# A change to a kernel

A Trainium2 kernel in raw Bass. Each change is traced through the code before it is run; then its result is given, and at the end why.

## The inputs

From the reference program:

~~~python
D_MODEL = 1024
BATCH = 1
SEQ = 1024
DEPTH = 2
NORM_EPS = 1e-6
D_FF = 4 * D_MODEL
QBLK = 128
NEG_INF = -1e30
FORCE_SCORE = 1e4
NUM_BUCKETS = 32
MAX_DISTANCE = 1024
LRU_WIDTH = D_MODEL // 2
LRU_BLOCKS = 8
LRU_BLOCK_DIM = LRU_WIDTH // LRU_BLOCKS
CONV_WIDTH = 4
LRU_C = 8.0
MLA_HEADS = 8
MLA_NOPE = 64
MLA_ROPE = 32
MLA_QK = MLA_NOPE + MLA_ROPE
MLA_V = 64
MLA_Q_RANK = 384
MLA_KV_RANK = 256
ROPE_THETA = 10000.0
HY_SPLITS = (LRU_WIDTH, LRU_WIDTH, MLA_Q_RANK, MLA_KV_RANK, MLA_ROPE)
HY_IN = sum(HY_SPLITS)
HY_OUT = LRU_WIDTH + MLA_HEADS * MLA_V
NSA_HEADS = 16
NSA_GROUPS = 2
NSA_HPG = NSA_HEADS // NSA_GROUPS
NSA_DK = 64
NSA_DV = 64
NSA_KV = NSA_GROUPS * NSA_DK
CMP_BLOCK = 32
CMP_STRIDE = 16
CMP_HIDDEN = 256
SLC_BLOCK = 64
SLC_TOPN = 8
WINDOW = 512
NSA_SPLITS = (NSA_HEADS * NSA_DK,) + (NSA_KV,) * 6 + (3 * NSA_HEADS,)
NSA_IN = sum(NSA_SPLITS)
NSA_OUT = NSA_HEADS * NSA_DV
N_EVEN = (DEPTH + 1) // 2
N_ODD = DEPTH // 2
~~~

The reference program's inputs, by name, type and shape:

~~~text
x: float32 [1, 1024, 1024]
rel_bias: float32 [32, 16]
norm_mix: float32 [2, 1024]
norm_mlp: float32 [2, 1024]
mlp_w1: float32 [2, 1024, 4096]
mlp_w2: float32 [2, 4096, 1024]
hy_w_in: float32 [1, 1024, 1696]
lru_conv_w: float32 [1, 4, 512]
lru_conv_b: float32 [1, 512]
lru_wa: float32 [1, 8, 64, 64]
lru_ba: float32 [1, 8, 64]
lru_wx: float32 [1, 8, 64, 64]
lru_bx: float32 [1, 8, 64]
lru_lambda: float32 [1, 512]
mla_q_norm: float32 [1, 384]
mla_kv_norm: float32 [1, 256]
mla_w_uq: float32 [1, 384, 768]
mla_w_ukv: float32 [1, 256, 1024]
mla_qn_q: float32 [1, 96]
mla_qn_k: float32 [1, 96]
hy_w_out: float32 [1, 1024, 1024]
nsa_w_in: float32 [1, 1024, 1840]
nsa_cmp_pos_k: float32 [1, 32, 64]
nsa_cmp_w1_k: float32 [1, 2048, 256]
nsa_cmp_w2_k: float32 [1, 256, 64]
nsa_cmp_pos_v: float32 [1, 32, 64]
nsa_cmp_w1_v: float32 [1, 2048, 256]
nsa_cmp_w2_v: float32 [1, 256, 64]
nsa_q_norm: float32 [1, 64]
nsa_k_norm: float32 [1, 3, 64]
nsa_w_out: float32 [1, 1024, 1024]
~~~

## The kernel

This version passes the check below. Parts that the changes do not touch are left out, as marked.

~~~python
from contextlib import ExitStack
import concourse.bass as bass
from concourse import mybir
F32 = mybir.dt.float32
F32R = mybir.dt.float32r
ALU = mybir.AluOpType
ACT = mybir.ActivationFunctionType
AX = mybir.AxisListType.X
P = 128
S = 1024
D = 1024
NT = S // P
# ... lines 13 to 24 left out
MH, MQK, MNOPE, MV = 8, 96, 64, 64
NH, NG, HPG, DK = 16, 2, 8, 64
NCMP = 63
# ... lines 28 to 33 left out
RW = (WB + 1) * P
# ... lines 35 to 62 left out
G_GQC, G_GKC = 297, 298
N_PRM = 299
def build_program(nc, xT, pieces, cst, sel, prm, gatew, relx, onehot, w1c, w2c, blkind, out):
    ctx = ExitStack()
    with ctx:
# ... lines 68 to 73 left out
        def at(name, word, shape, dt=F32):
# ... lines 75 to 79 left out
        ps = ctx.enter_context(nc.psum_tensor("ps", [P, 8, HALF], F32))
# ... lines 81 to 105 left out
        gains = small("gains", 4)
# ... lines 107 to 178 left out
        ZQ = at("ZQ", A0, [P, NT, NH * DK])
# ... lines 180 to 193 left out
        CK2 = at("CK2", A0 + 12672, [P, NG, DK], F32R)
        CKS = at("CKS", A0 + 12800, [P, NG, DK], F32R)
# ... lines 196 to 201 left out
        QHH = at("QHH", B0 + 6144, [P, 2, S], F32R)
        QLM = at("QLM", B0 + 8192, [P, 2, S], F32R)
        RSB = at("RSB", B0 + 10240, [P, 2, S])
# ... lines 205 to 207 left out
        RWB = at("RWB", B0 + 12288, [P, 4, RW])
# ... lines 209 to 216 left out
        STQ = at("STQ", G0, [P, 2, NT, 2, DK])
# ... lines 218 to 220 left out
        q_gain8 = sm[:, 28:29]
# ... lines 222 to 228 left out
        qh_d = dram("qh_d", [NH, DK, S])
        ql_d = dram("ql_d", [NH, DK, S])
# ... lines 231 to 284 left out
        q_hi = Again(m_lo, 5)
# ... lines 286 to 296 left out
        c_tp, c_mm, c_gelu, c_out, c_sm, c_sd, c_gate = (
            sem("cmp_" + x) for x in "TP mm gelu out small sd gate".split())
        gd_in = sem("gains_in")
        k_sc, k_tr, k_hi, k_lo, k_cp, k_zero = (sem("nsa_k_" + x) for x in "scaled tr hi lo copied zero".split())
        q_zero = sem("q_rows_zero")
        cb_in = sem("cb_in")
        t_st, t_tr, t_hi, t_lo = (sem("q_" + x) for x in "staged T hi lo".split())
        t_sv = [sem("q_saved0"), sem("q_saved1")]
        e_qk, e_add, e_max, e_sub, e_exp, e_norm, e_acc, e_gated, e_tp, e_tpev, e_pv, e_o = (
            sem("c_" + x) for x in "qk add max sub exp norm acc gated tp tpev pv o".split())
        i_tp, i_tpev, i_mm, i_dve, i_mtr, i_mtrev, i_sv = (
            sem("imp_" + x) for x in "tp tpev mm dve mtr mtrev saved".split())
# ... lines 309 to 408 left out
        SEL, WIN = 0, 1
# ... lines 410 to 429 left out
        def turned_q(rows):
            t = ps[0:rows, 0, P - 1:P]
            return bass.AP(t.tensor, t.offset, [list(t.ap[0]), [P, NT], [-1, P]])
# ... lines 433 to 552 left out
        def mlp_act(act, layer):
# ... lines 554 to 564 left out
            def comb_high(j):
# ... lines 566 to 571 left out
                A(SH[j][:] if j < 3 else U_hi[:, 0:4, T1], src, ACT.Copy).then_inc(s_shi.sem, 1)
            def unit_high(n, i):
# ... lines 574 to 580 left out
                A(ring(RH[i], n), src, ACT.Copy).then_inc(u_hi.sem, 1)
            def put_aside(u, j):
# ... lines 583 to 586 left out
                A((CX, CW, CY)[j][:], ps[:, U_BANKS[u % 2][(0, 2, 0)[j]], :], ACT.Copy).then_inc(f_copy.sem, 1)
# ... lines 588 to 595 left out
            def sub_high(q, i):
# ... lines 597 to 603 left out
                A(sub_tile(q % 3, i)[0], sub_raw(q, i), ACT.Copy).then_inc(q_hi.sem, 1)
# ... lines 605 to 642 left out
            for j in range(2):
                act.wait_ge(*p_in.at(64 * (L + 1)))
                A(U_hi[:, 4 * j:4 * j + 4, T1], U_raw[:, 4 * j:4 * j + 4, T1], ACT.Copy).then_inc(split_hi, 1)
            for s in range(2):
                act.wait_ge(*f_dn.at(14 * (14 * L + 13) + (8, 14)[s]))
                for m in range(4):
                    A(hid_hi[s][:, m, :], PHR[s][:, m, :], ACT.Copy).then_inc(hh, 1)
        def mlp_dve(dve, sum_first, norm_steps, layer):
# ... lines 651 to 661 left out
            def comb_low(j):
# ... lines 663 to 665 left out
                V_.tensor_tensor(lo, src, hi.bitcast(F32), ALU.subtract).then_inc(s_slo.sem, 1)
            def unit_low(n, i):
# ... lines 668 to 672 left out
                V_.tensor_tensor(ring(RL[i], n), src, ring(RH[i], n).bitcast(F32),
                                 ALU.subtract).then_inc(u_lod.sem, 1)
# ... lines 675 to 686 left out
            def hidden_sums(u):
# ... lines 688 to 692 left out
                V_.tensor_tensor(t[4], t[0], H21[:], ALU.subtract).then_inc(f_hid.sem, 1)
                dve.wait_ge(*f_hid.at(10 * gu + 7))
                V_.tensor_tensor(t[2], t[1], t[0], ALU.subtract).then_inc(f_hid.sem, 1)
                dve.wait_ge(*f_hid.at(10 * gu + 9))
                V_.tensor_tensor(t[5], t[3], t[2], ALU.subtract).then_inc(f_hid.sem, 1)
            def sub_low(q, i):
                dve.wait_ge(*q_hi.at(sub_no(L, q, i)))
                hi, lo = sub_tile(q % 3, i)
                V_.tensor_tensor(lo, sub_raw(q, i), hi.bitcast(F32), ALU.subtract).then_inc(q_lo.sem, 1)
# ... lines 702 to 814 left out
        def mlp_pool(pool, split_one, layer):
            G_ = nc.gpsimd
            L = layer
            def unit_sums(n):
# ... lines 819 to 822 left out
                G_.tensor_tensor(ring(RT[1], n), R[B12], R[B11], ALU.subtract).then_inc(u_add.sem, 1)
                pool.wait_ge(*u_add.at(4 * w + 1))
                G_.tensor_tensor(R[B12], R[B22], R[B12], ALU.subtract).then_inc(u_add.sem, 1)
# ... lines 826 to 830 left out
                G_.tensor_tensor(R[B11], R[B21], ring(RT[2], n), ALU.subtract).then_inc(u_add.sem, 1)
# ... lines 832 to 842 left out
            for j in range(2):
                pool.wait_ge(split_hi, p0 + 2 + j + 4)
                G_.tensor_tensor(U_lo[:, 4 * j:4 * j + 4, T1], U_raw[:, 4 * j:4 * j + 4, T1],
                                 U_hi[:, 4 * j:4 * j + 4, T1].bitcast(F32), ALU.subtract).then_inc(ready, 1)
# ... lines 847 to 957 left out
        def _(sp):
# ... lines 959 to 964 left out
            for p, piece in enumerate((0, 1, 4, 5, 6, 2, 3, 7, 8, 9, 10, 11)):
                if p >= 4:
                    sp.wait_ge(used, p - 3)
                if p == 1:
# ... lines 969 to 976 left out
                    nc.sync.dma_start(gains[0:DK, :], prm[0:DK, G_Q1:G_Q1 + 4]).then_inc(gd_in, 16)
                    nc.sync.dma_start(gains[DK:P, :], prm[0:DK, G_Q1:G_Q1 + 4]).then_inc(gd_in, 16)
# ... lines 979 to 1003 left out
            for kv in range(2):
                for g in range(NG):
                    rows = slice(DK * g, DK * (g + 1))
                    j = 2 * (1 - kv) + g
                    nc.sync.dma_start(T4[0:DK, j, :], KCV[rows, kv, :]).then_inc(t4_in, 16)
                    nc.sync.dma_start(T4[DK:P, j, 0:S - 1], KCV[rows, kv, 1:S]).then_inc(t4_in, 16)
# ... lines 1010 to 1034 left out
            def load_q(hd):
# ... lines 1036 to 1038 left out
                nc.sync.dma_start(high(hd)[0:DK].bitcast(F32), qh_d[hd]).then_inc(a_in[k], 16)
                nc.sync.dma_start(high(hd)[DK:P].bitcast(F32), qh_d[hd]).then_inc(a_in[k], 16)
                nc.sync.dma_start(low_mask(hd)[0:DK].bitcast(F32), ql_d[hd]).then_inc(a_in[k], 16)
                nc.sync.dma_start(low_mask(hd)[DK:DK + NSEL].bitcast(F32), mk_d[hd // HPG]).then_inc(a_in[k], 16)
            def save_mask(g):
                sp.wait_ge(i_mtrev, g + 1)
                nc.sync.dma_start(mk_d[g], MT16[g][:]).then_inc(i_sv, 16)
# ... lines 1046 to 1055 stand in the diff
                    for k in range(2):
                        sp.wait_ge(t_sv[k], 32 * 6)
                    sp.wait_ge(k_zero, 2)
                    load_q(0)
                    load_q(1)
# ... lines 1061 to 1066 stand in the diff
            load_bias(2)
            load_bias(3)
            save_mask(1)
# ... lines 1070 to 1081 left out
        def _(pool):
# ... lines 1083 to 1089 left out
            def split_low(t, p):
                k = p % 4
                pool.wait_ge(split_hi, t * 4 + (p + 4))
                for j in range(4):
                    x = slice(j * HALF, (j + 1) * HALF)
                    last = nc.gpsimd.tensor_tensor(W_lo[:, k, x], W_raw[:, k, x], W_hi[:, k, x].bitcast(F32), ALU.subtract)
# ... lines 1096 to 1118 left out
            for k in range(4):
                cols = slice(k * HALF, (k + 1) * HALF)
                nc.gpsimd.tensor_copy(W_hi[:, 0, cols], W_raw[:, 0, cols]).then_inc(split_hi, 1)
                pool.wait_ge(split_hi, k + 1)
                m = nc.gpsimd.tensor_tensor(W_lo[:, 0, cols], W_raw[:, 0, cols], W_hi[:, 0, cols].bitcast(F32), ALU.subtract)
# ... lines 1124 to 1149 left out
            for t in range(0, NT, 4):
                k = K[:, t:t + 4, :, 0:MNOPE].rearrange("p t h d -> p (t h) d")
                nc.gpsimd.tensor_tensor(k, k, rs[:, 64 + 8 * t:96 + 8 * t].unsqueeze(2).to_broadcast([P, 4 * MH, MNOPE]),
                                        ALU.mult).then_inc(k_nrm, 1)
            for U in range(M_ALL):
# ... lines 1155 to 1161 left out
                if U == 4 * NT + 1:
                    pool.wait_ge(split_hi, P_OUT0 + 4)
                    nc.gpsimd.tensor_tensor(W_lo[:, P_OUT0 % 4, :], W_raw[:, P_OUT0 % 4, :], W_hi0[:].bitcast(F32), ALU.subtract
# ... lines 1165 to 1175 left out
            split_one(P_OUT0 + 3)
            split_one(P_MLP0)
            split_one(P_MLP0 + 1)
# ... lines 1179 to 1192 stand in the diff
            stage_q(0)
            stage_q(1)
            for n in range(8):
                j, g, half = n // 4, n // 2 % 2, n % 2
                cols = slice(half * HALF, (half + 1) * HALF)
                hi, stack = ((KS2, KSS), (KW2, KWS))[j]
                if n == 4:
                    pool.wait_ge(c_mm, 2)
                    nc.gpsimd.memset(CKS[:].bitcast(F32), 0.0).then_inc(zeroed, 1)
                    nc.gpsimd.memset(CK2[:].bitcast(F32), 0.0).then_inc(zeroed, 1)
                    pool.wait_ge(zeroed, 3)
                    nc.gpsimd.memset(QLM2[DK:P].bitcast(F32), 0.0).then_inc(k_zero, 1)
                pool.wait_ge(k_hi, n + 1)
                nc.gpsimd.tensor_copy(stack[0:DK, g, cols], hi[0:DK, g, cols].bitcast(F32)).then_inc(k_cp, 1)
            pool.wait_ge(k_lo, 8)
# ... lines 1208 to 1216 stand in the diff
                p = PC[hd % 5][:]
                nc.gpsimd.tensor_tensor(p, p, cmax(hd).unsqueeze(2).to_broadcast([P, NT, NCMP]), ALU.subtract).then_inc(e_sub, 1)
            def add_up(hd):
# ... lines 1220 to 1226 left out
            def gate_p(hd):
                pool.wait_ge(e_acc, hd + 1)
                p = PC[hd % 5][:]
                nc.gpsimd.tensor_tensor(p, p, GATE[:, ::-1, hd * 3:hd * 3 + 1].to_broadcast([P, NT, NCMP]), ALU.mult
# ... lines 1231 to 1243 stand in the diff
                pool.wait_ge(x_ri, U // 2 + 1)
                nc.gpsimd.tensor_scalar(p, p, rinv[:, c:c + 1], GATE[:, i, hd * 3 + 1 + br:hd * 3 + 2 + br],
                                        ALU.mult, ALU.mult).then_inc(x_nm, 1)
# ... lines 1247 to 1266 left out
        def _(pe):
            mm = nc.tensor.matmul
# ... lines 1269 to 1279 left out
            def mm3(o, a_hi, a_lo, b_hi, b_lo, first, last, again=False):
                m = mm(o, a_hi, b_hi, start=first, stop=False, skip_group_check=again)
# ... lines 1282 to 1284 left out
                mm(o, a_hi, b_lo, start=False, stop=False, skip_group_check=again)
                return mm(o, a_lo, b_hi, start=False, stop=last, skip_group_check=again)
            def sum_squares(k, half):
# ... lines 1288 to 1291 left out
                for t in range(4):
                    m = mm(ps[:, 3 if k == 2 else 6, t:t + 1], NA[k == 2][:, t * P:(t + 1) * P], ones[:, 0:1], start=True, stop=True)
                m.then_inc(n_ssq, 1)
            def spread(k, half):
# ... lines 1296 to 1299 left out
                for t in range(4):
                    m = mm(ps[:, 3 if k == 2 else 7, t * P:(t + 1) * P], ones[:], ND[k == 2][:, t, :], start=True, stop=True)
# ... lines 1302 to 1320 left out
            def z0_unit(n):
                cols = slice(n % 2 * HALF, (n % 2 + 1) * HALF)
                def operands(kc):
                    w = slice(kc * COLS + n // 2 * P, kc * COLS + (n // 2 + 1) * P)
# ... lines 1325 to 1332 left out
            for t in range(NT):
                m = mm(ps[:, 5, t:t + 1], xacc[:, t * P:(t + 1) * P], ones[:, 0:1], start=True, stop=True)
            m.then_inc(n_ssq, 1)
            n_tab = ES_N + EW_N
            def table(j):
                if j < 4:
                    c0, c1 = j * HALF, min(n_tab, (j + 1) * HALF)
                    o, rows = ps[0:NH, 4 + j % 2, 0:c1 - c0], oh[:, c0:c1]
                else:
                    a0, a1 = 6 * (j - 4), min(16, 6 * (j - 3))
                    o = ps[0:NH, 4 + j % 2, 0:70 * (a1 - a0)].rearrange("p (a b) -> p a b", b=70)
                    rows = oh[:, n_tab:n_tab + 1120].rearrange("p (b a) -> p a b", a=16)[:, a0:a1, :]
# ... lines 1345 to 1348 left out
                mm(o, rel[:], rows, start=True, stop=True).then_inc(b_ready, 1)
# ... lines 1350 to 1529 left out
            def out_proj(p0, k, low0):
                def unit_(n, kc):
                    c, cols = n % 8, slice(n // 8 * HALF, (n // 8 + 1) * HALF)
                    w = slice(kc * COLS + c % 2 * P, kc * COLS + (c % 2 + 1) * P)
# ... lines 1534 to 1602 left out
            def compress(kv):
                pe.wait_ge(w_in, 32 * (kv + 1))
                pe.wait_ge(c_tp, 2 * kv + 2)
                for c in range(16):
                    for j in range(2):
                        m = mm(ps[:, 2 * kv + j, 0:NG * NCMP].rearrange("p (g n) -> p g n", g=NG),
                               W1C[2 * kv + c // 8][:, c % 8, j * P:(j + 1) * P], TP[:, :, c, :], start=c == 0, stop=c == 15)
                m.then_inc(c_mm, 1)
            def turn_k(n):
# ... lines 1612 to 1615 left out
                    pe.wait_ge(k_lo, n - 3)
                for t in range(4):
                    for e in range(2):
# ... lines 1619 to 1631 stand in the diff
            compress(0)
            for n in range(4):
                turn_k(n)
# ... lines 1635 to 1638 left out
            turn_q(0)
            pe.wait_ge(c_gelu, 4)
            pe.wait_ge(w_in, 80)
            for u in range(4):
                for k in range(2):
                    m = mm(ps[0:NCMP, 3, u * DK:(u + 1) * DK], HCT[:, u, k, :], W2C[:, u // 2, k, :],
# ... lines 1645 to 1654 left out
            for g in range(NG):
                m = nc.tensor.transpose(ps[:, 6, g * DK:g * DK + NCMP], CKD[:, g].rearrange("p a d -> p (a d)"),
                                        ident[0:NCMP, 0:NCMP])
            m.then_inc(k_tr, 1)
            pe.wait_ge(k_hi, 8)
# ... lines 1660 to 1678 stand in the diff
                if hd:
                    pe.wait_ge(e_tpev, hd)
                if hd >= HPG:
# ... lines 1682 to 1684 left out
                for t in range(NT):
                    m = nc.tensor.transpose(ps[0:NCMP, 4 + t // 4, t % 4 * P:t % 4 * P + P], PC[hd % 5][:, NT - 1 - t, :], ident)
                m.then_inc(e_tp, 1)
            def cmp_weigh(pair):
# ... lines 1689 to 1695 left out
                for half in range(2):
                    for e in range(2):
                        m = mm(ps[DK * e:DK * (e + 1), 6 + half, :], CV[:, 2 * pair // HPG, :],
                               PTC[e][:, half * HALF:(half + 1) * HALF], start=True, stop=True)
                m.then_inc(e_pv, 1)
            def imp_turn(g):
                pe.wait_ge(e_acc, HPG * (g + 1))
                pe.wait_ge(e_tpev, NH - 1 if g else HPG)
                for t in range(NT):
                    m = nc.tensor.transpose(ps[0:NCMP, 4 + t // 4, t % 4 * P:t % 4 * P + P], PACC[:, g, NT - 1 - t, :], ident)
                m.then_inc(i_tp, 1)
            def imp_sum(g):
                pe.wait_ge(i_tpev, g + 1)
                pe.wait_ge(e_o, NH - 2 if g else HPG)
                for t in range(NT):
                    m = mm(ps[:, 7, t * NSEL:(t + 1) * NSEL], PAT[:, t * P:(t + 1) * P], cs[0:NCMP, C_OV:C_OV + NSEL],
# ... lines 1712 to 1722 left out
            def scores(U):
# ... lines 1724 to 1734 left out
                for c0, c1 in ((at_, min(HALF, end)), (HALF, end)):
# ... lines 1736 to 1739 left out
                    mm(o, high(hd)[:, i * P:(i + 1) * P], stack[:, g, k0 * P + c:k0 * P + c + w], start=True, stop=False)
                    m = mm(o, low_mask(hd)[:, i * P:(i + 1) * P], second[:, g, k0 * P + c:k0 * P + c + w], start=False, stop=True)
                m.then_inc(x_qk, 1)
# ... lines 1743 to 1750 stand in the diff
                    cmp_weigh((n - 5) // 2)
                if n == NH + 2:
                    imp_sum(1)
# ... lines 1754 to 1777 left out
            def weigh_p(s):
# ... lines 1779 to 1785 left out
                for kb in range(nb):
                    for e in range(2):
                        m = mm(ps[DK * e:DK * (e + 1), 6 + i // 4, i % 4 * P:i % 4 * P + P],
# ... lines 1789 to 1807 left out
        def _(act):
# ... lines 1809 to 1826 left out
            def normed(k, half):
                q, cols = index(k, half), slice(half * HALF, (half + 1) * HALF)
                act.wait_ge(n_ms, q + 1)
                A(msq[:, 8 + 4 * half:12 + 4 * half], msq[:, 4 * half:4 * half + 4], ACT.Sqrt).then_inc(n_sd, 1)
                for c in range(KC):
                    act.wait_ge(n_uf, KC * (q - 1) + c + 1)
                    A(U_hi[:, c, cols], NU[1][:, c % 2, :] if k == 2 else H[:, c, cols], ACT.Copy).then_inc(n_hi, 1)
# ... lines 1834 to 1846 left out
            A(sm[:, 4:8], sm[:, 0:4], ACT.Exp, scale=-1.0).then_inc(sp_act, 1)
            for c in range(KC):
# ... lines 1849 to 1851 left out
                A(U_hi[:, c, :], H[:, c, :], ACT.Copy, scale=pr[:, G_MIX0 + c:G_MIX0 + c + 1]).then_inc(n_hi, 1)
# ... lines 1853 to 1859 left out
            for t in range(NT):
                A(xdiag[:, t, :], ident, ACT.Copy, scale=xr1[:, t:t + 1]).then_inc(n_dg, 1)
            def table_out(j):
# ... lines 1863 to 1865 left out
                A(esb[:, c0:c1], ps[0:NH, 4 + j % 2, 0:c1 - c0], ACT.Copy).then_inc(b_evac, 1)
# ... lines 1867 to 1869 left out
            A(xrs[:], bank(6, 2), ACT.Copy).then_inc(x_rows, 1)
# ... lines 1871 to 1876 left out
            def z0_out(c):
                for half in range(2):
# ... lines 1879 to 1882 left out
                    if c < 9:
                        z = qlat[:, c - 4, cols] if c < 7 else kvlat[:, c - 7, cols]
                        A(z, src, ACT.Copy).then_inc(z_evac, 1)
# ... lines 1886 to 1893 left out
                    elif c == 9:
                        A(krope[:, cols], ps[0:ROPE, n % 4, :], ACT.Copy).then_inc(z_evac, 1)
                    else:
                        if c == 13:
                            act.wait_ge(m_ssq, 2)
                        A(xg[:, c - 10, cols], src, ACT.Copy).then_inc(z_evac, 1)
# ... lines 1900 to 1913 left out
            def decay(c):
                act.wait_ge(sp_dve, SP_COUNT)
                act.wait_ge(l_sig, 2 * c + 1)
                A(lr[:, c, :], LA[c % 2][:], ACT.Tanh, scale=sm[:, 20 + c:21 + c]).then_inc(l_tanh, 1)
                act.wait_ge(l_tanh, c + 1)
                A(LA[c % 2][:], LA[c % 2][:], ACT.Exp, scale=sm[:, 24 + c:25 + c]).then_inc(l_exp, 1)
# ... lines 1920 to 1939 left out
            A(bank(6, 2), xrs[:], ACT.Copy).then_inc(x_rows, 1)
# ... lines 1941 to 1944 left out
            for c in range(KVC):
                act.wait_ge(m_g, c + 1)
                A(kvl_hi[:, c, :], kvlat[:, c, :], ACT.Copy).then_inc(m_hi, 1)
# ... lines 1948 to 1954 left out
            for c in range(QRC):
                act.wait_ge(m_g, KVC + c + 1)
                A(ql_hi[:, c, :], qlat[:, c, :], ACT.Copy).then_inc(m_hi, 1)
            act.wait_ge(m_rs, 1)
            for t in range(NT):
# ... lines 1960 to 1963 left out
                A(hsq[:, t % 2, :], bank(b), ACT.Square, scale=rsd[:, 8 + t:9 + t]).then_inc(h_sq, 1)
                A(K[:, t, :, 0:MNOPE], bank(b).rearrange("p (h d) -> p h d", h=MH), ACT.Copy,
                  scale=rsd[:, 8 + t:9 + t]).then_inc(m_upev, 1)
                act.wait_ge(m_up, 2 * t + 2)
                A(V[:, t, :], bank(b + 1), ACT.Copy, scale=rsd[:, 8 + t:9 + t]).then_inc(m_upev, 1)
            act.wait_ge(l_done, LC)
            def query_square(j, t):
                n = 2 * NT + NT * j + t
                act.wait_ge(h_red, n - NT - 1)
                if j == 0:
                    A(hsq[:, t % 2, 0:384], ps[:, (n + 4) % 8, 0:384], ACT.Square, scale=rsd[:, t:t + 1]).then_inc(h_sq, 1)
# ... lines 1975 to 1977 left out
            def query_out(j, t):
# ... lines 1979 to 1981 left out
                A(Q[:, t, 4 * j:4 * j + 4, :], ps[:, b, 0:384].rearrange("p (h d) -> p h d", h=4), ACT.Copy,
                  scale=rsd[:, t:t + 1]).then_inc(m_upev, 1)
# ... lines 1984 to 1997 left out
            def m_head(pair, j):
                x, half, n = j // 2, j % 2, M_NO["head", pair, j]
                act.wait_ge(a_t, n + 1)
                A(QK[pair % 2][0:MQK, x, half * HALF:(half + 1) * HALF], ps[0:MQK, 4 + n % 2, :], ACT.Copy,
                  scale=pr[0:MQK, G_GQC + x // 2:G_GQC + x // 2 + 1]).then_inc(a_cpa, 1)
# ... lines 2003 to 2007 left out
            def m_copy(U):
                if U >= 4:
                    act.wait_ge(a_pv, U // 2 - 1)
                for j, k0, k1 in m_halves(U):
                    n = M_NO["prob", U, j]
                    act.wait_ge(a_t, n + 1)
                    A(MT[U % 4][:, k0 * P:k1 * P], ps[:, 4 + n % 2, 0:(k1 - k0) * P], ACT.Copy).then_inc(a_cpa, 1)
            def m_out(pair):
                act.wait_ge(a_pv, NT * (pair + 1))
                A(MIX[:, pair, 0:HALF], ps[:, 6, :], ACT.Copy).then_inc(a_ev, 1)
            def mix_high(c):
                if c >= 4:
                    act.wait_ge(a_ev, 2 * (c - 4) + 2)
                A(U_hi[:, c, :], lr[:, c, :] if c < 4 else MIX[:, c - 4, :], ACT.Copy).then_inc(x_hi, 1)
# ... lines 2022 to 2065 left out
            for p in (P_IN1, P_IN1 + 2, P_KC1, P_KV1, P_GATE1):
                for t in range(4 if p == P_KC1 else 2 if p == P_GATE1 else NT):
                    act.wait_ge(z_ready, n + 1 + Z0)
                    b = Z1_BANKS[n % 7]
                    if p < P_KC1:
# ... lines 2071 to 2074 left out
                        A(ZQ[:, t, c0:c0 + HALF], bank(b), ACT.Copy).then_inc(z_evac, 1)
                    elif p == P_KC1:
                        A(KCV[:, t // 2, t % 2 * HALF:(t % 2 + 1) * HALF], ps[:, b, :], ACT.Copy).then_inc(z_evac, 1)
                    elif p == P_KV1:
# ... lines 2079 to 2082 left out
                        for i in range(2):
                            j = 2 * first[i]
                            m = A(KV[:, t, j:j + 2].rearrange("p j g d -> p (j g d)"), ps[:, b, i * COLS:(i + 1) * COLS], ACT.Copy)
# ... lines 2086 to 2098 left out
            def hidden_c(kv):
                act.wait_ge(c_mm, kv + 1)
                for j in range(2):
                    A(HCT[:, 2 * kv:2 * kv + 2, j, :], ps[:, 2 * kv + j, 0:NG * NCMP].rearrange("p (g n) -> p g n", g=NG),
                      ACT.Gelu_apprx_tanh).then_inc(c_gelu, 1)
            hidden_c(0)
            for n in range(8):
                j, g, half = n // 4, n // 2 % 2, n % 2
                if n == 4:
                    hidden_c(1)
# ... lines 2109 to 2120 stand in the diff
            act.wait_ge(k_tr, 9)
            act.wait_ge(zeroed, 3)
            A(CK2[:, :, 0:NCMP], ps[:, 6, 0:P].rearrange("p (g n) -> p g n", g=NG)[:, :, 0:NCMP], ACT.Copy,
              scale=gains[:, 1:2]).then_inc(k_hi, 1)
            def cmp_turned(hd):
                act.wait_ge(e_tp, hd + 1)
                if hd >= 2:
                    act.wait_ge(e_pv, hd // 2)
# ... lines 2129 to 2135 stand in the diff
                act.wait_ge(i_tp, g + 1)
                if g:
                    act.wait_ge(i_mm, g)
                A(PAT[:], bank(4, 2)[0:NCMP, :], ACT.Copy).then_inc(i_tpev, 1)
            def mask_turned(g):
                act.wait_ge(i_mtr, g + 1)
                A(MT16[g][:], bank(4 + 2 * g, 2)[0:NSEL, :], ACT.Copy).then_inc(i_mtrev, 1)
            def expo(U):
# ... lines 2144 to 2146 left out
                A(p, p, ACT.Exp, bias=nmx[:, U % 16:U % 16 + 1], scale=-1.0, accum_out=sums[:, U % 32:U % 32 + 1]
                  ).then_inc(x_exp, 1)
            def cmp_exp(hd):
                p = PC[hd % 5]
                if max_on_pool(hd):
                    act.wait_ge(e_sub, (hd + 1) // 2)
                    A(p[:], p[:], ACT.Exp, scale=-1.0).then_inc(e_exp, 1)
                else:
                    act.wait_ge(e_max, hd + 1)
                    for t in range(NT):
# ... lines 2157 to 2164 stand in the diff
                    cmp_turned(n - 3)
                if n >= 5 and n % 2:
                    cmp_out((n - 5) // 2)
# ... lines 2168 to 2175 left out
            def copy_p(U):
                if U >= 4:
                    act.wait_ge(x_pv, U // 2 - 1)
                for n, k0, k1 in chunk_list(U):
                    act.wait_ge(x_t, n + 1)
                    A(PT[U % 4][:, k0 * P:k1 * P], ps[:, 4 + n % 2, 0:(k1 - k0) * P], ACT.Copy).then_inc(x_cpa, 1)
# ... lines 2182 to 2193 left out
            for c in range(KC):
                act.wait_ge(x_ev, 2 * c + 2)
                A(U_hi[:, c, :].rearrange("p (t n) -> p t n", t=NT), mixed(c), ACT.Copy).then_inc(x_hi, 1)
# ... lines 2197 to 2201 left out
            for half in range(2):
                for dc in range(KC):
                    act.wait_ge(dn_free, 4 + 8 * (2 * MLP_UNITS - 2 + half) + dc + 1)
                    cols = slice(half * HALF, (half + 1) * HALF)
# ... lines 2206 to 2208 left out
        def _(dve):
# ... lines 2210 to 2225 left out
            def diagonals(k, half):
# ... lines 2227 to 2232 left out
                V_.tensor_tensor(ND[k == 2][:], ident.unsqueeze(1).to_broadcast([P, 4, P]),
                                 rsd[:, 4 * half:4 * half + 4].unsqueeze(2).to_broadcast([P, 4, P]), ALU.mult).then_inc(n_dg, 4)
            def low(k, half, c):
                q, cols = index(k, half), slice(half * HALF, (half + 1) * HALF)
                dve.wait_ge(n_hi, KC * q + c + 1)
                V_.tensor_tensor(U_lo[:, c, cols], NU[1][:, c % 2, :] if k == 2 else H[:, c, cols], U_hi[:, c, cols].bitcast(F32),
                                 ALU.subtract).then_inc(n_lo, 1)
            def scaled(k, half, g0, c):
                q, cols = index(k, half), slice(half * HALF, (half + 1) * HALF)
# ... lines 2242 to 2322 left out
            for c in range(KC):
                dve.wait_ge(n_hi, c + 1)
                V_.scalar_tensor_tensor(U_lo[:, c, :], H[:, c, :], pr[:, G_MIX0 + c:G_MIX0 + c + 1],
                                        U_hi[:, c, :].bitcast(F32), ALU.mult, ALU.subtract).then_inc(n_lo, 1)
# ... lines 2327 to 2422 left out
            V_.tensor_tensor(kr[:], ps[:, 5, 0:NT * ROPE].rearrange("p (t d) -> p t d", t=NT),
                             xr1[:].unsqueeze(2).to_broadcast([P, NT, ROPE]), ALU.mult).then_inc(m_krope, 1)
# ... lines 2425 to 2438 left out
            V_.tensor_tensor(k1, k1, t2, ALU.subtract).then_inc(m_krope, 1)
# ... lines 2440 to 2455 left out
            V_.tensor_tensor(ss_k, ss_k, cmx[:].unsqueeze(2).to_broadcast([P, NT, MH]), ALU.add).then_inc(m_krope, 1)
# ... lines 2457 to 2467 left out
            def q_finish(k, part):
# ... lines 2469 to 2483 left out
                elif part == 1:
                    dve.wait_ge(q_nrm, 8 * k + 1)
                    x = X[:, :, :, MNOPE:MQK]
                    V_.tensor_tensor(x, x, pr[:, G_GQ + MNOPE:G_GQ + MQK].unsqueeze(1).unsqueeze(1)
                                     .to_broadcast([P, NT, h1 - h0, ROPE]), ALU.mult).then_inc(q_nrm, 1)
# ... lines 2489 to 2496 left out
                else:
                    dve.wait_ge(q_nrm, 8 * k + 6)
                    V_.tensor_tensor(X1, X1, t2, ALU.subtract).then_inc(q_nrm, 1)
                    V_.tensor_tensor(X2, X2, t1, ALU.add).then_inc(q_nrm, 1)
            for t in range(NT):
                if t == 1:
# ... lines 2503 to 2505 left out
                    V_.tensor_tensor(K[:, :, :, MNOPE:MQK], kr[:].unsqueeze(2).to_broadcast([P, NT, MH, ROPE]),
                                     rs[:, 64:128].rearrange("p (t h) -> p t h", t=NT).unsqueeze(3)
                                     .to_broadcast([P, NT, MH, ROPE]), ALU.mult).then_inc(k_nrm, 1)
# ... lines 2509 to 2540 left out
            def mix_low(c):
                dve.wait_ge(x_hi, K_ORDER.index(c) + 1)
                V_.tensor_tensor(U_lo2[:, c - 6, :] if c >= 6 else U_lo[:, c, :], lr[:, c, :] if c < 4 else MIX[:, c - 4, :], U_hi[:, c, :].bitcast(F32),
                                 ALU.subtract).then_inc(x_lo, 1)
            def weight_low(j):
                k, cols = (P_OUT0 + 1) % 4, slice(j * HALF, (j + 1) * HALF)
                dve.wait_ge(split_hi, P_OUT0 + 5)
                m = V_.tensor_tensor(W_lo[:, k, cols], W_raw[:, k, cols], W_hi[:, k, cols].bitcast(F32), ALU.subtract)
# ... lines 2549 to 2588 left out
            def add_out(k, n):
                c, cols = n % 8, slice(n // 8 * HALF, (n // 8 + 1) * HALF)
# ... lines 2591 to 2604 left out
            V_.tensor_scalar(q_gain8, gains[:, 0:1], float(DK) ** -0.5, None, ALU.mult)
            def compress_in(kv):
# ... lines 2607 to 2610 left out
                for g in range(NG):
                    src = T4[:, 2 * (1 - kv) + g, 0:1]
                    src = bass.AP(src.tensor, src.offset, [list(src.ap[0]), [2, 16], [16, NCMP]])
                    V_.tensor_tensor(TP[:, g], src,
                                     pr[:, G_POS + 16 * kv:G_POS + 16 * (kv + 1)].unsqueeze(2).to_broadcast([P, 16, NCMP]),
                                     ALU.add).then_inc(c_tp, 1)
            for n in range(N_SQ1):
# ... lines 2618 to 2622 left out
                else:
                    first = slice(None) if word(P_KV1) < word(P_KV1 + 1) else slice(None, None, -1)
                    V_.tensor_reduce(ssk[:].rearrange("p (j t g) -> p j t g", j=2, g=NG)[:, first, t],
                                     SQR[:, t % 2, :].rearrange("p (j g d) -> p j g d", j=2, g=NG), AX, ALU.add).then_inc(h_red, 1)
# ... lines 2627 to 2634 left out
            for j in range(2):
                dve.wait_ge(z_evac, 3 * NT + 4 + ZE)
                V_.tensor_tensor(KV[:, :, 2 * j], KV[:, :, 2 * j],
                                 rsk[:, 16 * j:16 * j + 16].rearrange("p (t g) -> p t g", g=NG).unsqueeze(3)
                                 .to_broadcast([P, NT, NG, DK]), ALU.mult).then_inc(k_sc, 1)
            compress_in(1)
            def key_low(n):
                j, g, half = n // 4, n // 2 % 2, n % 2
                cols = slice(half * HALF, (half + 1) * HALF)
                hi, stack = ((KS2, KSS), (KW2, KWS))[j]
# ... lines 2645 to 2663 stand in the diff
            dve.wait_ge(c_sm, 1)
            V_.tensor_tensor(CTMP[:], CKN[:], CKN[:], ALU.mult).then_inc(c_sm, 1)
            dve.wait_ge(c_sm, 2)
            V_.tensor_reduce(cmx[0:NCMP, 0:2], CTMP[:], AX, ALU.add).then_inc(c_sm, 1)
            dve.wait_ge(c_sm, 3)
            V_.tensor_scalar(cmx[0:NCMP, 2:4], cmx[0:NCMP, 0:2], 1.0 / DK, EPS, ALU.mult, ALU.add).then_inc(c_sm, 1)
            dve.wait_ge(c_sd, 1)
            V_.reciprocal(cmx[0:NCMP, 6:8], cmx[0:NCMP, 4:6]).then_inc(c_sm, 1)
            dve.wait_ge(c_sm, 5)
            for a in range(2):
                m = V_.tensor_tensor(CKD[:, :, a, :], CKN[:], cmx[0:NCMP, 6:8].unsqueeze(2).to_broadcast([NCMP, NG, DK]),
# ... lines 2675 to 2677 left out
            dve.wait_ge(c_gate, 1)
            V_.tensor_copy(GATE[:].rearrange("p t n -> p (t n)"), ps[:, 2, 0:NT * GATES]).then_inc(c_sm, 1)
            dve.wait_ge(const_in, 32)
# ... lines 2681 to 2688 stand in the diff
                p = PC[hd % 5][:]
                dve.wait_ge(e_qk, hd + 1)
                if hd == 0:
# ... lines 2692 to 2698 left out
                cb = bass.AP(cb.tensor, cb.offset, [list(cb.ap[0]), [8, NT], [1, NCMP]])
                V_.scalar_tensor_tensor(p, bank(2, 2).rearrange("p (t n) -> p t n", t=NT)[:, :, g * DK:g * DK + NCMP], -1.0, cb,
                                        ALU.mult, ALU.subtract).then_inc(e_add, 1)
                dve.wait_ge(e_add, hd + 1)
                V_.tensor_reduce(cmax(hd), p, AX, ALU.min).then_inc(e_max, 1)
            def cmp_norm(hd):
# ... lines 2705 to 2713 left out
                V_.tensor_tensor(p, p, cmx[:].unsqueeze(2).to_broadcast([P, NT, NCMP]), ALU.mult).then_inc(e_norm, 1)
                dve.wait_ge(e_norm, n0 + 4)
                V_.scalar_tensor_tensor(p, p, 1.17549435e-38, p, ALU.is_ge, ALU.mult).then_inc(e_norm, 1)
            def choose(g):
# ... lines 2718 to 2732 left out
                    V_.match_replace(REP[:, t, :], M8[:, t, :], SCO[:, t, :], FILL).then_inc(i_dve, 1)
                dve.wait_ge(i_dve, n0 + 2 + 2 * NT)
                V_.tensor_scalar(REP[:], REP[:], FILL, -1.0, ALU.is_equal, ALU.add).then_inc(i_dve, 1)
# ... lines 2736 to 2743 stand in the diff
                    cmp_norm(n - 1)
                if n == HPG + 4:
                    choose(0)
            def bias(U):
# ... lines 2748 to 2754 left out
                rows = (RSB, RSB2)[hd // 2 % 2][:, hd % 2, S - n:S] if br == SEL else RWB[:, hd % 4, RW - n:RW]
                V_.tensor_tensor_reduce(PX[U % 7][:, 0:n], bank(2 * (U % 2), 2)[:, first_col(nb):first_col(nb) + n], rows, -1.0, 3.0e38, ALU.add, ALU.min,
# ... lines 2757 to 2789 left out
            for c in range(KC):
                dve.wait_ge(x_hi, c + 1 + XL0)
                V_.tensor_tensor(U_lo[:, c, :].rearrange("p (t n) -> p t n", t=NT), mixed(c),
                                 U_hi[:, c, :].rearrange("p (t n) -> p t n", t=NT).bitcast(F32), ALU.subtract).then_inc(x_lo, 1)
# ... lines 2794 to 2798 left out
def layouts(inp):
# ... lines 2800 to 2861 left out
    def rows(dist, top):
# ... lines 2863 to 2912 left out
~~~

## The check

Each version is built for the chip and then run in the instruction-level simulator with its race detector on. The run must end, and the outputs must be finite and agree with the reference within bounds. A version can fail by a data race, a semaphore race, a deadlock, NaN or inf, wrong values, a read of memory that it has not written, or a refusal by the build. The simulator fills memory that was never written with NaN and refuses most reads of bytes that still belong to an earlier tile. The race detector takes semaphore waits and drains, with what follows from them, as order. Queue order serves between TensorE's matmuls and transposes, except in the row-tile case below; on another engine it does not order a compute instruction's write after an earlier compute instruction's read, whatever the distance. It also counts as data races, when nothing orders them, two engines on one PSUM bank and 32-partition quadrant, reads included; two matmuls from different row tiles of one tiling mode into one bank and quadrant; and two Pool instructions in which different Q7 cores both read or both write the same 16 partitions, the cores being counted from each operand's start partition. A wait on an engine's compute instruction covers its earlier compute instructions. Most reads of SBUF or PSUM bytes last written under another tensor's name are refused, padding included.

## Change 1, to the kernel above

~~~diff
--- before.py
+++ after.py
@@ -1046,10 +1046,11 @@
             load_bias(0)
             load_bias(1)
             for hd in range(NH):
-                sp.wait_ge(t_hi, hd + 1)
-                nc.sync.dma_start(qh_d[hd], QHH[0:DK, hd % 2, :].bitcast(F32)).then_inc(t_sv[hd % 2], 16)
-                sp.wait_ge(t_lo, hd + 1)
-                nc.sync.dma_start(ql_d[hd], QLM[0:DK, hd % 2, :].bitcast(F32)).then_inc(t_sv[hd % 2], 16)
+                q, rows = hd // 2, slice(hd % 2 * DK, hd % 2 * DK + DK)
+                sp.wait_ge(t_hi, q + 1)
+                nc.sync.dma_start(qh_d[hd], QHH[rows, q % 2, :].bitcast(F32)).then_inc(t_sv[q % 2], 16)
+                sp.wait_ge(t_lo, q + 1)
+                nc.sync.dma_start(ql_d[hd], QLM[rows, q % 2, :].bitcast(F32)).then_inc(t_sv[q % 2], 16)
                 if hd == 13:
                     save_mask(0)
                     sp.wait_ge(i_sv, 16)
@@ -1061,6 +1062,7 @@
             sp.wait_ge(e_qk, NH)
             for k in range(2):
                 sp.wait_ge(t_sv[k], 32 * (NH // 2))
+            sp.wait_ge(q_zero, 1)
             load_q(2)
             load_q(3)
             sp.wait_ge(e_add, NH)
@@ -1179,14 +1181,14 @@
             mlp_pool(pool, split_one, 0)
             split_groups(2, P_IN1)
             rs_t = rs[:].rearrange("p (t h) -> p t h", t=NT)
-            def stage_q(hd):
-                if hd == 0:
+            def stage_q(q):
+                if q == 0:
                     pool.wait_ge(h_rs, 2 + 3)
                     pool.wait_ge(c_tp, 4)
-                if hd >= 2:
-                    pool.wait_ge(t_tr, hd - 1)
-                nc.gpsimd.tensor_tensor(STQ[:, hd % 2], ZQ[:, :, hd * DK:(hd + 1) * DK].unsqueeze(2).to_broadcast([P, NT, 2, DK]),
-                                        rs_t[:, :, hd:hd + 1].unsqueeze(3).to_broadcast([P, NT, 2, DK]), ALU.mult
+                if q >= 2:
+                    pool.wait_ge(t_tr, q - 1)
+                nc.gpsimd.tensor_tensor(STQ[:, q % 2], ZQ[:, :, 2 * q * DK:(2 * q + 2) * DK].rearrange("p t (a d) -> p t a d", a=2),
+                                        rs_t[:, :, 2 * q:2 * q + 2].unsqueeze(3).to_broadcast([P, NT, 2, DK]), ALU.mult
                                         ).then_inc(t_st, 1)
             pool.wait_ge(z_evac, Z1_UNITS + ZE)
             nc.gpsimd.memset(CB[:].rearrange("p g h n -> p (g h) n")[:, :, 63:CB_N], NEG).then_inc(zeroed, 1)
@@ -1208,9 +1210,7 @@
             pool.wait_ge(k_cp, 8)
             nc.gpsimd.memset(KW2[DK:DK + NSEL].bitcast(F32), 0.0).then_inc(k_zero, 1)
             pool.wait_ge(k_hi, 9)
-            nc.gpsimd.tensor_copy(CKS[0:DK, :, 0:NCMP], CK2[0:DK, :, 0:NCMP].bitcast(F32)).then_inc(k_cp, 1)
             pool.wait_ge(t_st, 2)
-            pool.wait_ge(k_cp, 9)
             pool.wait_ge(k_zero, 2)
             def below_max(hd):
                 pool.wait_ge(e_max, hd + 1)
@@ -1231,13 +1231,17 @@
                                         ).then_inc(e_gated, 1)
             pool.wait_ge(c_sm, 8)
             for n in range(NH + 2):
-                if n + 2 < NH:
-                    stage_q(n + 2)
+                if n % 2 == 0 and n // 2 + 2 < NH // 2:
+                    stage_q(n // 2 + 2)
                 if n >= 2:
                     add_up(n - 2)
                     gate_p(n - 2)
                 if n < NH and max_on_pool(n):
                     below_max(n)
+            pool.wait_ge(e_qk, NH)
+            for k in range(2):
+                pool.wait_ge(t_sv[k], 32 * (NH // 2))
+            nc.gpsimd.memset(QLM[DK:P].bitcast(F32), 0.0).then_inc(q_zero, 1)
             for U in range(N_ALL):
                 hd, br, i, k0, nb = unit(U)
                 p, c = PX[U % 7][:, 0:nb * P], U % 8
@@ -1619,13 +1623,13 @@
                         m = mm(ps[DK * e:DK * (e + 1), 4 + n % 4, t * P:(t + 1) * P], KV[:, 4 * half + t, 2 * j, g, :], ident,
                                start=True, stop=True)
                 m.then_inc(k_tr, 1)
-            def turn_q(hd):
-                pe.wait_ge(t_st, hd + 1)
-                if hd:
-                    pe.wait_ge(t_hi, hd)
-                    pe.wait_ge(t_lo, hd)
+            def turn_q(q):
+                pe.wait_ge(t_st, q + 1)
+                if q:
+                    pe.wait_ge(t_hi, q)
+                    pe.wait_ge(t_lo, q)
                 for t in range(NT):
-                    m = nc.tensor.transpose(ps[:, t // 4, t % 4 * P:t % 4 * P + P], STQ[:, hd % 2, t].rearrange("p a d -> p (a d)"),
+                    m = nc.tensor.transpose(ps[:, t // 4, t % 4 * P:t % 4 * P + P], STQ[:, q % 2, t].rearrange("p a d -> p (a d)"),
                                             ident)
                 m.then_inc(t_tr, 1)
             pe.wait_ge(z_evac, Z1_UNITS + ZE)
@@ -1660,19 +1664,20 @@
             pe.wait_ge(k_lo, 8)
             pe.wait_ge(c_sm, 8)
             def cmp_scores(hd):
-                pe.wait_ge(t_hi, hd + 1)
-                pe.wait_ge(t_lo, hd + 1)
+                q, rows = hd // 2, slice(hd % 2 * DK, hd % 2 * DK + DK)
+                pe.wait_ge(t_hi, q + 1)
+                pe.wait_ge(t_lo, q + 1)
                 if hd == 0:
-                    pe.wait_ge(k_cp, 9)
                     pe.wait_ge(k_lo, 9)
-                    pe.wait_ge(q_zero, 1)
                 else:
                     pe.wait_ge(e_add, hd)
                 for i in range(NT):
                     j = NT - 1 - i
                     o = ps[:, 2 + j // 4, j % 4 * P:j % 4 * P + P]
-                    mm(o, QHH[:, hd % 2, i * P:(i + 1) * P], CKS[:].rearrange("p g n -> p (g n)"), start=True, stop=False)
-                    m = mm(o, QLM[:, hd % 2, i * P:(i + 1) * P], CK2[:].rearrange("p g n -> p (g n)"), start=False, stop=True)
+                    q_hi, q_lo_ = QHH[rows, q % 2, i * P:(i + 1) * P], QLM[rows, q % 2, i * P:(i + 1) * P]
+                    mm(o, q_hi, CK2[rows].rearrange("p g n -> p (g n)"), start=True, stop=False)
+                    mm(o, q_hi, CKS[rows].rearrange("p g n -> p (g n)"), start=False, stop=False)
+                    m = mm(o, q_lo_, CK2[rows].rearrange("p g n -> p (g n)"), start=False, stop=True)
                 m.then_inc(e_qk, 1)
             def cmp_turn(hd):
                 pe.wait_ge(e_gated, hd + 1)
@@ -1743,8 +1748,8 @@
             for n in range(NH + 4):
                 if n == 0:
                     cmp_scores(n)
-                if n + 1 < NH:
-                    turn_q(n + 1)
+                if n % 2 == 0 and n // 2 + 1 < NH // 2:
+                    turn_q(n // 2 + 1)
                 if 0 < n < NH:
                     cmp_scores(n)
                 if n >= 5 and n % 2:
@@ -2109,12 +2114,12 @@
                 act.wait_ge(k_tr, n + 1)
                 A((KS2, KW2)[j][:, g, half * HALF:(half + 1) * HALF], ps[:, 4 + n % 4, :], ACT.Copy,
                   scale=gains[:, 2 + j:3 + j]).then_inc(k_hi, 1)
-            def q_high(hd):
-                act.wait_ge(t_tr, hd + 1)
-                if hd >= 2:
-                    act.wait_ge(e_qk, hd - 1)
-                    act.wait_ge(t_sv[hd % 2], 32 * (hd // 2))
-                A(QHH[:, hd % 2, :].rearrange("p (t n) -> p t n", t=NT), turned_q(P), ACT.Copy, scale=q_gain8).then_inc(t_hi, 1)
+            def q_high(q):
+                act.wait_ge(t_tr, q + 1)
+                if q >= 2:
+                    act.wait_ge(e_qk, 2 * q - 2)
+                    act.wait_ge(t_sv[q % 2], 64 * (q // 2))
+                A(QHH[:, q % 2, :].rearrange("p (t n) -> p t n", t=NT), turned_q(P), ACT.Copy, scale=q_gain8).then_inc(t_hi, 1)
             q_high(0)
             act.wait_ge(c_sm, 4)
             A(cmx[0:NCMP, 4:6], cmx[0:NCMP, 2:4], ACT.Sqrt).then_inc(c_sd, 1)
@@ -2129,7 +2134,7 @@
                 A(PTC[hd % 2][:], bank(4, 2)[0:NCMP, :], ACT.Copy).then_inc(e_tpev, 1)
             def cmp_out(pair):
                 act.wait_ge(e_pv, pair + 1)
-                act.wait_ge(t_st, 2 * pair + 2)
+                act.wait_ge(t_st, pair + 1)
                 for half in range(2):
                     A(mixed(pair)[:, 4 * half:4 * half + 4], out_T(6 + half), ACT.Copy).then_inc(e_o, 1)
             def imp_turned(g):
@@ -2157,8 +2162,8 @@
                         m = A(p[:, t], p[:, t], ACT.Exp, bias=cmax(hd)[:, t:t + 1], scale=-1.0)
                     m.then_inc(e_exp, 1)
             for n in range(NH + 4):
-                if n + 1 < NH:
-                    q_high(n + 1)
+                if n % 2 == 0 and n // 2 + 1 < NH // 2:
+                    q_high(n // 2 + 1)
                 if 1 <= n <= NH:
                     cmp_exp(n - 1)
                 if 3 <= n < NH + 3:
@@ -2645,19 +2650,17 @@
                 dve.wait_ge(k_hi, n + 1)
                 V_.scalar_tensor_tensor(stack[DK:P, g, cols], ps[DK:P, 4 + n % 4, :], gains[DK:P, 2 + j:3 + j],
                                         hi[DK:P, g, cols].bitcast(F32), ALU.mult, ALU.subtract).then_inc(k_lo, 1)
-            def q_low(hd):
-                dve.wait_ge(t_hi, hd + 1)
-                if hd >= 2:
-                    dve.wait_ge(e_qk, hd - 1)
-                    dve.wait_ge(t_sv[hd % 2], 32 * (hd // 2))
-                V_.scalar_tensor_tensor(QLM[0:DK, hd % 2, :].rearrange("p (t n) -> p t n", t=NT), turned_q(DK), q_gain8[0:DK],
-                                        QHH[0:DK, hd % 2, :].rearrange("p (t n) -> p t n", t=NT).bitcast(F32),
+            def q_low(q):
+                dve.wait_ge(t_hi, q + 1)
+                if q >= 2:
+                    dve.wait_ge(e_qk, 2 * q - 2)
+                    dve.wait_ge(t_sv[q % 2], 64 * (q // 2))
+                V_.scalar_tensor_tensor(QLM[:, q % 2, :].rearrange("p (t n) -> p t n", t=NT), turned_q(P), q_gain8,
+                                        QHH[:, q % 2, :].rearrange("p (t n) -> p t n", t=NT).bitcast(F32),
                                         ALU.mult, ALU.subtract).then_inc(t_lo, 1)
             dve.wait_ge(gd_in, 32)
             for n in range(8):
                 key_low(n)
-                if n == 3:
-                    V_.memset(QLM[DK:P].bitcast(F32), 0.0).then_inc(q_zero, 1)
             dve.wait_ge(c_out, 1)
             o5 = ps[0:NCMP, 3, 0:4 * DK].rearrange("p (u d) -> p u d", u=4)
             V_.tensor_copy(CKN[:], o5[:, 0:2]).then_inc(c_sm, 1)
@@ -2681,8 +2684,8 @@
             dve.wait_ge(c_sm, 8)
             q_low(0)
             dve.wait_ge(k_hi, 9)
-            V_.scalar_tensor_tensor(CKS[DK:P, :, 0:NCMP], ps[DK:P, 6, 0:P].rearrange("p (g n) -> p g n", g=NG)[:, :, 0:NCMP],
-                                    gains[DK:P, 1:2], CK2[DK:P, :, 0:NCMP].bitcast(F32), ALU.mult, ALU.subtract
+            V_.scalar_tensor_tensor(CKS[:, :, 0:NCMP], ps[:, 6, 0:P].rearrange("p (g n) -> p g n", g=NG)[:, :, 0:NCMP],
+                                    gains[:, 1:2], CK2[:, :, 0:NCMP].bitcast(F32), ALU.mult, ALU.subtract
                                     ).then_inc(k_lo, 1)
             def cmp_bias(hd):
                 g = hd // HPG
@@ -2736,8 +2739,8 @@
                 dve.wait_ge(i_dve, n0 + 3 + 2 * NT)
                 V_.tensor_scalar(REP[:], REP[:], -NEG, None, ALU.mult).then_inc(i_dve, 1)
             for n in range(NH + 1):
-                if n + 1 < NH:
-                    q_low(n + 1)
+                if n % 2 == 0 and n // 2 + 1 < NH // 2:
+                    q_low(n // 2 + 1)
                 if n < NH:
                     cmp_bias(n)
                 if n >= 1:
~~~

### Trace

1. The hunks in order.
- SP stores: `qh_d[hd]`, `ql_d[hd]` come from `rows` of slot `q % 2`, `q = hd // 2`; `t_hi`, `t_lo`, `t_sv` go by pair.
- SP: new `wait_ge(q_zero, 1)` before `load_q(2)`.
- Pool `stage_q(q)`: two heads in `STQ[:, q % 2]`.
- Pool: the copy into `CKS[0:DK]` and the wait `k_cp, 9` go.
- Pool loop: `stage_q` on even `n`; then a memset of `QLM[DK:P]` behind `e_qk` 16 and `t_sv` 256.
- PE `turn_q(q)`: banks 0, 1.
- PE `cmp_scores`: three matmuls of 64 rows from partition 0 or 64 into banks 2, 3; the waits on `k_cp`, `q_zero` go.
- PE, ACT, DVE loops: `turn_q`, `q_high`, `q_low` on even `n`.
- ACT `q_high`, DVE `q_low`: waits `e_qk` 2q-2, `t_sv` 64·(q//2); `q_low` writes all 128 rows.
- ACT `cmp_out`: `t_st, pair + 1`.
- DVE: the early memset of `QLM` goes; `CKS` is written on all partitions.

2. Counts. `t_st`, `t_tr`, `t_hi`, `t_lo` each end at 8 (q = 0..7). Pair q puts four DMAs, 64, on `t_sv[q % 2]`: pairs 0, 2, 4, 6 give 256 on `t_sv[0]`, the odd pairs 256 on `t_sv[1]`. The end wait `32 * (NH // 2)` = 256 is met exactly. `q_high(2)` waits `t_sv[0]` 64 (pair 0 saved), `q_high(7)` waits `t_sv[1]` 192 (pairs 1, 3, 5). Could another pair's increments fill these? Pair q's stores wait on `t_hi` q+1, which `q_high(q)` raises after its own wait, so only older pairs count.

3. The unchanged wait at `hd == 13`: `sp.wait_ge(t_sv[k], 32 * 6)` = 192 for both k. In the old code `t_sv[0]` stood at 7·32 = 224 issued there and `t_sv[1]` at 224; 192 meant heads 0..11, with heads 12 and 13 in flight behind. Did the old wait lie below increments in flight? Yes by count, but the store of head 12 waited `t_hi` 13, which followed `act.wait_ge(t_sv[0], 192)`; so every increment above 192 was ordered after 192 was reached. New code: `t_sv[0]` has pairs 0, 2, 4 (192) and pair 6 (heads 12, 13, up to 256) issued. Pair 6's stores wait `t_hi` 7, after `q_high(6)` with `t_sv[0]` 64·3 = 192. `t_sv[1]` has pairs 1, 3, 5 issued, exactly 192, pair 7 not yet issued by SP. The value 192 is unambiguous on both semaphores.

4. What `load_q(0)`, `load_q(1)` overwrite. `high` and `low_mask` are among the lines left out. The wait `k_zero, 2` covers the memset of `QLM2[DK:P]`, and the loads of heads 2, 3 wait `e_qk` 16 and `t_sv` 256, which fits heads 0, 1 going to the second buffers and heads 2, 3 to `QHH`/`QLM`. `load_q(2)` writes `low_mask[DK:DK + NSEL]`, which the new memset also covers; `sp.wait_ge(q_zero, 1)` orders the two. The memset follows all PE reads (`e_qk` 16) and all stores (`t_sv` 256); the last `q_low` write precedes those through `t_lo`. PE's `scores` reaches the zeroed rows through `a_in`, raised by DMAs issued after `q_zero`.

5. Cycle through the new memset? Pool waits `t_sv[1]` 256, which needs SP past `hd == 13`: `save_mask(0)` waits `i_mtrev` 1, fed by `imp_turn(0)` (`e_acc` 8, `e_tpev` 8), `imp_sum(0)` (`e_o` 8), DVE `choose(0)` at n = 12. None of these needs Pool work after its loop. `q_high(7)` at ACT n = 12 needs `t_sv[1]` 192, heads 10, 11, issued before `hd == 13`. After the memset Pool starts the unit loop; SP's `load_bias(2)` and `save_mask(1)` come later than the stores of heads 14, 15, so the memset waits on nothing behind it.

6. Loop order, run by hand. PE: n=0 `cmp_scores(0)`, `turn_q(1)`; n=1 `cmp_scores(1)`; n=2 `turn_q(2)`, `cmp_scores(2)`; n=12 `turn_q(7)`. Pool n=0 `stage_q(2)` waits `t_tr` 1; n=2 `stage_q(3)` waits `t_tr` 2; n=10 `stage_q(7)` waits `t_tr` 6, the transpose of pair 5 from the same slot. ACT n=2: `q_high(2)` waits `t_tr` 3 and `e_qk` 2 (heads 0, 1, the readers of slot 0). `turn_q(2)` needs `t_st` 3 (Pool n=0), `t_hi` 2, `t_lo` 2 (ACT, DVE n=0). DVE n=0: `q_low(1)` precedes `cmp_bias(0)` and needs `turn_q(1)`, which needs no `e_add`. DVE n=2: `q_low(2)` needs `t_hi` 3; ACT before it runs `cmp_exp(0)`, needing `e_max` or `e_sub` of head 0, available from n=0. `cmp_scores(2)` needs `t_lo` 2 and `e_add` 2, both earlier. Every wait points backwards.

7. Banks 0, 1. `q_low(q)` waits `t_hi` q+1, so ACT's read ends first; `turn_q(q+1)` waits both `t_hi` and `t_lo` q+1 before rewriting. `q_low` now reads quadrants 2, 3 as well, under the same waits.

8. Row tiles. Even heads run from partition 0, odd heads from 64, both into banks 2, 3. The Trainium skill, "PSUM — Partial Sum Buffer", says different row tiles must not write one bank at once. `pe.wait_ge(e_add, hd)` comes after DVE's `wait_ge(e_qk, hd)`, so head hd-1's matmuls are complete before head hd begins. Within a head all 24 matmuls share one row tile. `lhsT` and `rhs` start on the same partition. Each 128-column group opens with `start=True` and closes before the next opens, so cleared bits harm no open sum.

9. `CK2`, `CKS`. `CKD` holds the normed keys twice (`a` in 0, 1), so bank 6 rows 64..127 repeat rows 0..63; `gains` is loaded on both halves. `CK2` is the high part on all rows, `CKS` now the low part on all rows; hi·hi + hi·lo + lo·hi is the old sum. Column 63 of each group comes from the Pool memsets; ACT waits `zeroed` 3 before `k_hi` 9, DVE waits `k_hi` 9, PE waits `k_lo` 9. DVE's wider read of bank 6 follows ACT's through `k_hi` 9. The dropped `k_cp, 9` guarded only the dropped copy.

10. `stage_q` and `cmp_out`. `ZQ` columns 2q·64 to (2q+2)·64 view as [P, 8, 2, 64]; after the transpose head 2q sits on rows 0..63, head 2q+1 on 64..127, matching `rows`. `q_gain8` comes from `gains[:, 0:1]` on 128 partitions. `mixed(pair)` is left out; the old wait meant heads 2·pair, 2·pair+1 staged, and `t_st` pair+1 means the same. Consecutive `STQ` writes to one slot are ordered by `t_tr`.

11. The removed early memset. `QLM[DK:P]` is now written by `q_low` before any read. `QHH` rows come from `q_high`. The memory's earlier users are among the lines left out; rows 64..127 are now first written later than before, after `c_sm` 8. All `q_low` SBUF inputs start at partition 0.

12. No printed line shows a fault. The riskiest new accesses are the alternating row tiles into banks 2, 3, closed by `pe.wait_ge(e_add, hd)`, and the late Pool memset of `QLM[DK:P]`, closed by `e_qk` 16, `t_sv` 256 and `q_zero`. The version should pass.

Verdict before the run: it passes the check (chance of passing: 77 in 100).

### Result

The version failed with a data race.

~~~text
RaceCondition: Serialization hazard (Pool instruction with Q7 core 4 writing SBUF partitions 64-79 then Pool instruction with Q7 core 0 writing SBUF partitions 64-79): the earlier instruction is Pool instruction #427 and engine Pool is only synchronized with Pool instructions through #426 when the current instruction issues; two Q7 cores both reading, or both writing, the same 16 SBUF partitions at the same time can corrupt data and hang the Pool engine (seen on trn2 hardware). Make the Pool engine wait for the earlier instruction's completion before it issues the current one.
Earlier instruction:
I-2039 :  PL TensorTensor wait:S[c_acc]>=16 out=[dt.float32@PC0_244_set:[[504, 128], [1, 504]]] in=[dt.float32@PC0_244_set:[[504, 128], [1, 504]], dt.float32@GATE_194_set+381:[[384, 128], [-48, 8], [0, 63]]] op=AluOpType.mult  update:S[c_gated]++1
Current instruction:
I-2043 :  PL Memset wait:S[q_saved1]>=256 out=[dt.float32@QLM_219_set+131072:[[2048, 64], [1, 2048]]] mode=Const constant=0  update:S[q_rows_zero]++1
~~~

## Trying a fix

I-2039 is `gate_p(15)`: its output starts at partition 0, so Q7 core 4 writes partitions 64-79. I-2043 is the new memset of `QLM[DK:P]`: it starts at 64, so core 0 writes them. The `c_acc` 16 wait belongs to I-2039 and covers Pool only through #426. The memset's `e_qk` and `t_sv` waits do not cover #427, and queue order does not join the cores. The new memset line set it off. It needs `e_gated` 16 first. The same slip lies behind it: the unit loop's `tensor_scalar`, likely on all partitions, can follow while the memset runs, since only `load_q(2)` waits for `q_zero`. Pool must wait for `q_zero` 1 too. Both waits belong beside the memset, keeping its place after QLM's last readers.

~~~diff
--- before.py
+++ after.py
@@ -1242,5 +1242,7 @@
             for k in range(2):
                 pool.wait_ge(t_sv[k], 32 * (NH // 2))
+            pool.wait_ge(e_gated, NH)
             nc.gpsimd.memset(QLM[DK:P].bitcast(F32), 0.0).then_inc(q_zero, 1)
+            pool.wait_ge(q_zero, 1)
             for U in range(N_ALL):
                 hd, br, i, k0, nb = unit(U)
~~~

Sixteen `gate_p` calls raise `e_gated` to exactly 16, all queued before the memset, and the memset alone raises `q_zero` to 1. Both waits therefore look back at Pool's own work and add no cycle. They order core 4 of `gate_p(15)` before core 0 of the memset, and the memset before the unit loop. The remaining risk is a fault later in the unit phase, where several lines are left out; it looks small. Chance of passing: 88 in 100.

The patched version passed the check.

The run confirms that the two waits together remove the hazard; neither was tested alone, and the patched version was not run on a chip. It cures the fault: Pool's completion order was missing and is now supplied. It gives up the overlap of the memset with `gate_p(15)` and with the unit loop's first Pool work. No message reported the second hazard, between the memset and the unit loop. That `tensor_scalar` covers all partitions is only likely, as the declaration of `PX` is left out. No other printed place shows the slip.

## Why change 1 failed

The check counts Q7 cores from each operand's start partition, and the message reports corruption and hangs on trn2. The Trainium skill, "GPSIMD Engine Reference", agrees that consecutive Pool instructions are no barrier between cores. Before the change, the memset of `QLM[DK:P]` ran on DVE. The printed Pool memsets from partition 64 had waits in front: `zeroed` 3 for `QLM2`, `k_cp` 8 for `KW2`.

The trace in hindsight. Step 12 went wrong, after a check in step 4 that was too narrow. Step 4 says "The memset follows all PE reads (`e_qk` 16) and all stores (`t_sv` 256)". That holds for the score reads before `load_q(2)`, but it checks only accesses to the bytes of `QLM`. Step 12 then called the memset "closed by `e_qk` 16, `t_sv` 256 and `q_zero`" and said "No printed line shows a fault"; both statements are false.

Step 5 placed the memset between the Pool loops only to look for a cycle, and no step compared its partitions with those of its Pool neighbours, although the check's text names two cores on the same 16 partitions. The waits around the `KW2[DK:DK + NSEL]` memset (`k_cp` 8 before, `k_zero` 2 after) showed the pattern that the patched version now follows.

The semaphore counts of steps 2, 3 and 6 recount correctly.

To carry over. When a change adds or moves a Pool instruction, compare the start partition and the span of each of its operands with those of the Pool instructions before and after it, whatever tensors they touch. Where both write or both read the same partitions from different start partitions, look for a Pool wait that covers the completion of the earlier one, on its own semaphore or on one that follows from it.
